# A change to a kernel

A Trainium2 kernel in Tile for eight cores. Each change is traced through the code before it is run; then its result is given, and at the end why.

## The inputs

From the reference program:

~~~python
D_MODEL = 1024
BATCH = 1
SEQ = 256
DEPTH = 2
D_MIX = D_MODEL
NSA_HEADS = 8
NSA_KV_GROUPS = 2
NSA_HEAD_DIM = 64
NSA_REP = NSA_HEADS // NSA_KV_GROUPS
CMP_BLOCK = 32
CMP_STRIDE = 16
CMP_HIDDEN = 128
SEL_BLOCK = 64
SEL_TOPN = 16
WINDOW = 512
Q_BLOCK = 128
HG_HEADS = 4
HG_DK = 128
HG_DV = 128
HG_CHUNK = 64
D_FF = 2816
ROPE_THETA = 10000.0
EPS = 1e-6
NEG = -1e30
NSA_Q_COLS = NSA_HEADS * NSA_HEAD_DIM
NSA_KV_COLS = NSA_KV_GROUPS * NSA_HEAD_DIM
NSA_GATE_COLS = 3 * NSA_HEADS
HG_K_COLS = HG_HEADS * HG_DK
HG_V_COLS = HG_HEADS * HG_DV
N_IN = NSA_Q_COLS + 6 * NSA_KV_COLS + NSA_GATE_COLS + 2 * HG_K_COLS + 2 * HG_V_COLS
kernel_name = "nsa_hgrn2_macaron_hybrid"
_first_inputs = setup_float32
_narrow_inputs = setup_float32
~~~

The reference program's inputs, by name, type and shape, before any split over the cores:

~~~text
x: bfloat16 [1, 256, 1024]
ffn1_norm: bfloat16 [2, 1024]
ffn1_w_gate: bfloat16 [2, 1024, 2816]
ffn1_w_up: bfloat16 [2, 1024, 2816]
ffn1_w_down: bfloat16 [2, 2816, 1024]
mix_norm: bfloat16 [2, 1024]
w_in: bfloat16 [2, 1024, 3352]
q_norm: bfloat16 [2, 64]
k_norm: bfloat16 [2, 3, 64]
cmp_pos: bfloat16 [2, 2, 32, 64]
cmp_w1: bfloat16 [2, 2, 32, 64, 128]
cmp_w2: bfloat16 [2, 2, 128, 64]
hgrn_lb_logits: bfloat16 [2, 512]
hgrn_out_norm: bfloat16 [2, 128]
w_out: bfloat16 [2, 1024, 1024]
ffn2_norm: bfloat16 [2, 1024]
ffn2_w_gate: bfloat16 [2, 1024, 2816]
ffn2_w_up: bfloat16 [2, 1024, 2816]
ffn2_w_down: bfloat16 [2, 2816, 1024]
~~~

## The kernel

This version passes the check below. Parts that the changes do not touch are left out, as marked.

~~~python
import math
import numpy as np
import ml_dtypes
import concourse.bass as bass
from concourse import mybir
ALU = mybir.AluOpType
ACTF = mybir.ActivationFunctionType
AX = mybir.AxisListType
F32 = mybir.dt.float32
F16 = mybir.dt.float16
BF = mybir.dt.bfloat16
I16 = mybir.dt.int16
# ... lines 13 to 16 left out
ZMIN = -44.0
# ... lines 18 to 24 left out
def make_consts():
    t = np.arange(128)
    ident = np.eye(128)
# ... lines 28 to 71 left out
class Ev:
    def __init__(self):
        self.t = None
class Sched:
# ... lines 76 to 82 left out
        self.end = 0.0
        self.n = 0
        self.fill = None
    def spawn(self, gen, prio, t=None):
        end = self.end
        th = dict(g=gen, p=prio, t=self.end if t is None else t, e=None, n=self.n)
        self.n += 1
        self.threads.append(th)
        self._advance(th)
        self.end = end
# ... lines 93 to 110 left out
    def run(self):
        while self.threads:
            best = None
            for th in self.threads:
# ... lines 115 to 120 left out
                else:
                    eng, c, a, f = r
                    s = max(th["t"] + (self.lat if th["e"] not in (None, eng) else 0.06), self.free.get(eng, 0.0))
                    if a:
                        s = self._bank_time(a, s)
                        if s is None:
                            continue
                    key = (s, th["p"], th["n"])
                if best is None or key < best[0]:
                    best = (key, th, s)
            assert best is not None, [t["r"] for t in self.threads]
            _, th, s = best
            r = th["r"]
            if r[0] == "W":
                th["t"] = s
                th["e"] = "W"
                self.end = s
# ... lines 138 to 145 stand in the diff
                self._settle(s)
                self.banks -= a
                if f:
                    self.pending.append((s + c, f))
            self._advance(th)
# ... lines 151 to 162 left out
def P(c, a=0, f=0):
    return ("P", c, a, f)
def A(c, f=0):
    return ("A", c, 0, f)
def D(c, f=0):
# ... lines 168 to 173 stand in the diff
    return ("AT", t)
def W_(ev):
    return ("W", ev)
# ... lines 177 to 183 stand in the diff
    dcb = nc.inline_tensor(cbn, name="cbf")
    dcs = nc.inline_tensor(csn, name="ccs")
    pid = nc.sync.partition_id()
    grp = pid // 4
    hh = pid // 2
    par = pid % 2
    S = Sched()
    from contextlib import ExitStack
    with ExitStack() as st:
        cp = st.enter_context(tc.sbuf_pool(name="const", bufs=1))
        wp = st.enter_context(tc.sbuf_pool(name="wts", bufs=1))
        sp = st.enter_context(tc.sbuf_pool(name="work", bufs=1))
        xp = st.enter_context(tc.sbuf_pool(name="xch", bufs=2))
        pp = st.enter_context(tc.psum_pool(name="ps", bufs=7))
        def bank(nm="b"):
            return pp.tile([128, 512], F32, name=nm, tag="b")
        SC.preload_act_table_set("natural_log_exp_and_others")
        zt = cp.tile([128, 512], BF, name="zt")
        V.memset(zt[:], 0.0)
        warm = pp.tile([128, 512], F32, name="warm", tag="warm", bufs=1)
        def fill(n):
            for _ in range(n):
                PE.matmul(warm[:], lhsT=zt[:, 0:128], rhs=zt[:], start=True, stop=True)
        S.fill = fill
        stream = []
        clock = [1.0]
        def ld(dst, src, cost, most=4.5):
            d = SP.dma_start(out=dst, in_=src)
            cost = max(cost, 0.4)
            j, held = len(stream) - 1, cost
            while j >= 0 and held + stream[j][1] <= most and len(stream) - j < 7:
                held += stream[j][1]
                j -= 1
            j = min(j, len(stream) - 2)
            if j >= 0:
                tc.add_manual_dep(
                    d.ins,
                    stream[j][0].ins.name,
                    mybir.DependencyInfo(mybir.DependencyClass.Sync, mybir.DependencyReason.DATA),
                    reason="stream",
                )
            stream.append((d, cost))
            clock[0] = max(clock[0], S.end) + 1.05 * cost
            return clock[0] + 2.2
        cb = cp.tile([128, 128 * 4 + 34], BF, name="cb")
        SC.dma_start(out=cb[:], in_=dcb[:, :])
        rowsA = cp.tile([32, 128], BF, name="rowsA")
        rowsB = cp.tile([32, 128], BF, name="rowsB")
        V.memset(rowsA[:], 0.0)
        V.memset(rowsB[:], 1.0)
        SC.dma_start(out=rowsA[0:8, :], in_=ins["ffn1_norm"][0].rearrange("(k p) -> k p", p=128))
        xt = cp.tile([128, 2, 1024], BF, name="xt")
        t_x = [ld(xt[:, a, :], ins["x"][0, 128 * a : 128 * a + 128, :], 0.78) for a in range(2)]
        identb, bones, causal = cb[:, 0:128], cb[:, 128:256], cb[:, 256:384]
# ... lines 238 to 244 stand in the diff
        ident = cp.tile([128, 128], F16, name="identh")
        cc3 = cp.tile([128, 3], F32, name="cc3")
        V.memset(onesh[:], 1.0)
        V.memset(cc3[:, 0:1], EPS)
        V.memset(cc3[:, 1:2], math.log(16.0))
# ... lines 250 to 259 stand in the diff
            ld(wg[:, 0:4, :], g3[:, 0:4, :], 1.1)
            tt.append(ld(wg[:, 4:8, :], g3[:, 4:8, :], 1.1))
            ld(wu[:, 0:4, :], u3[:, 0:4, :], 1.1)
# ... lines 263 to 269 stand in the diff
        lmask = cmt[:, 1152:1792]
        cst = cp.tile([128, 640], F16, name="cst")
        cosf, sinf, rotm = cst[:, 0:256], cst[:, 256:512], cst[:, 512:640]
        def load_mix(l):
            w = {}
            wi = ins["w_in"][l].rearrange("(k p) c -> p k c", p=128)
            DD = w["D"] = wp.tile([128, 8, 512], BF, name=f"wD{l}")
# ... lines 277 to 301 stand in the diff
                for h in range(2):
                    w["tc"] = ld(
                        w1[64 * c : 64 * c + 64, 16 * h : 16 * h + 16, :],
                        ins["cmp_w1"][l, c, 16 * h : 16 * h + 16].rearrange("l d e -> d l e"),
                        1.46,
                    )
            w["W2"] = wp.tile([128, 2, 64], BF, name=f"w2{l}")
            ld(w["W2"][:], ins["cmp_w2"][l].rearrange("c e d -> e c d"), 0.18)
            w["O"] = wp.tile([128, 1024], BF, name=f"wO{l}")
            ld(w["O"][0:64, :], ins["w_out"][l][bass.ds(pid * 64, 64), :], 0.4)
            w["to"] = ld(w["O"][64:128, :], ins["w_out"][l][bass.ds(pid * 64 + 512, 64), :], 0.4)
            return w
        W = {}
        W["ffn1", 0] = load_ffn("ffn1", 0)
        xo = cp.tile([128, 2, 128], BF, name="xo")
        ld(xo[:], ins["x"][0].rearrange("(a p) d -> p a d", p=128)[:, :, bass.ds(pid * 128, 128)], 0.36)
        rowsC = cp.tile([32, 128], BF, name="rowsC")
        V.memset(rowsC[:], 0.0)
# ... lines 320 to 330 stand in the diff
            t_lg = ld(lgr[:, l, :], ins["hgrn_lb_logits"][l : l + 1, bass.ds(hh * 128, 128)].broadcast_to([128, 128]), 0.18)
        W["ffn2", 0] = load_ffn("ffn2", 0)
        cols = cp.tile([128, 32], F32, name="cols")
        gfull = cols[:, 0:8]
        lbc = cp.tile([128, 4], F32, name="lbc")
        lbr = cp.tile([128, 3, 128], F32, name="lbr")
        omlb = lbc[:, 3:4]
        lbrow, omlbrow = lbr[:, 1, :], lbr[:, 2, :]
        def own_gain(n, l):
            i = {"ffn1": 8, "mix": 10, "ffn2": 12}[n] + l
            return cols[:, i : i + 1]
        def rows_in(rows, c0, n):
            ps = bank()
            PE.matmul(ps[:, 0:32], lhsT=rows[:], rhs=identb[0:32, 0:32], start=True, stop=True)
            yield D(0.08, f=1)
            V.tensor_copy(cols[:, c0 : c0 + n], ps[:, 0:n])
        ev = {}
        def E_(k):
            if k not in ev:
                ev[k] = Ev()
            return ev[k]
        def done(k):
            E_(k).t = S.end
# ... lines 354 to 357 left out
            V.tensor_copy(w["D"][:, :, 64:128], w["D"][:, :, 0:64])
            done(("dup", l))
        def prep_mix(l):
# ... lines 361 to 379 left out
            yield P(0.1, a=1)
            ps = bank()
            PE.matmul(ps[:, 0:32], lhsT=w["pos"][:], rhs=identb[0:32, 0:32], start=True, stop=True)
            yield D(0.1, f=1)
            posT = cp.tile([128, 32], BF, name=f"posT{l}")
            V.tensor_copy(posT[:], ps[:, 0:32])
            yield P(0.8, a=2)
            pb = [bank(), bank()]
            for i in range(32):
                for c in range(2):
                    h = slice(64 * c, 64 * c + 64)
# ... lines 391 to 394 left out
                        start=i == 0,
                        stop=i == 31,
                    )
            w["cb"] = cp.tile([128, 2], F32, name=f"cbias{l}")
            yield D(0.15, f=2)
# ... lines 400 to 425 stand in the diff
            w["ksw"] = cp.tile([128, 256], F16, name=f"ksw{l}")
            w["gl"] = cp.tile([128, 2, 16], F16, name=f"gl{l}")
            w["kcT"] = cp.tile([64, 16], F16, name=f"kcT{l}")
            w["V"] = [cp.tile([128, 256], F16, name=f"V{l}{h}") for h in range(2)]
        def wt(shape, dt, nm, a, bufs=1):
            return sp.tile(shape, dt, name=f"{nm}{a}", tag=f"{nm}{a}", bufs=bufs)
        xs = [None, None]
        def bc(ap, n):
            return ap.unsqueeze(1).to_broadcast([ap.shape[0], n, 128])
        def v3(ap, n):
            return ap.rearrange("p (n f) -> p n f", n=n)
        def own_cols():
            yield AT(t_rc)
            yield P(0.1, a=1)
            yield from rows_in(rowsC, 8, 6)
            yield P(0.2, a=1)
            ps = bank()
            for a in range(2):
                PE.matmul(ps[:, 128 * a : 128 * a + 128], lhsT=xo[:, a, :], rhs=identb, start=True, stop=True)
            for a in range(2):
                yield D(0.2, f=a)
# ... lines 447 to 453 stand in the diff
            yield A(0.19)
            act(r[:, 0:1], ssx, ACTF.Ln, bias=epsc, scale=1.0 / 1024)
            yield A(0.19)
            act(r[:, 1:2], r[:, 0:1], ACTF.Exp, bias=ln16c, scale=-0.5)
            R["rc"] = r[:, 1:2]
            R["erc"].t = S.end
            yield D(0.17)
            dg = wt([128, 128], F16, "rdiag", a)
            V.tensor_scalar(dg[:], identb, r[:, 1:2], None, ALU.mult)
            yield P(0.1, a=1)
            ps = bank()
            PE.matmul(ps[:, 0:128], lhsT=onesh[:], rhs=dg[:], start=True, stop=True)
            yield A(0.16, f=1)
            rb = wt([128, 128], F32, "rbc", a)
            act(rb[:], ps[:, 0:128], ACTF.Copy)
            R["rb"] = rb
            R["erb"].t = S.end
        def start_rstd(a, ssx):
            R = dict(erc=Ev(), erb=Ev())
            S.spawn(rstd(a, ssx, R), a)
            return R
        def first_inputs(a):
# ... lines 476 to 487 left out
            xa = xi[:].bitcast(F16)
            for q in range(2):
                yield P(0.4, a=1)
                ps = bank()
                for j in range(4):
                    k = 4 * q + j
                    PE.matmul(
                        ps[:, 128 * j : 128 * j + 128],
                        lhsT=xt[:, a, 128 * k : 128 * k + 128],
                        rhs=identb,
# ... lines 498 to 501 left out
                V.scalar_tensor_tensor(
                    xa[:, 4 * q : 4 * q + 4, 0:128],
                    v3(ps[:], 4),
                    1.0 / 16,
                    gfull[:, 4 * q : 4 * q + 4].unsqueeze(2).to_broadcast([128, 4, 128]),
                    ALU.mult,
                    ALU.mult,
                )
            return xa, ss[:]
        def ffn(n, l, a, xa, ssx):
# ... lines 512 to 637 stand in the diff
                SP.dma_start(out=outs[0][0, 128 * a : 128 * a + 128, :], in_=of[:].rearrange("p r f -> p (r f)"))
                return None
            payi = xp.tile([128, 130], I16, name=f"pay{a}")
            pay = payi[:].bitcast(F16)
            sq = wt([128, 128], BF, "sq", a)
# ... lines 643 to 653 stand in the diff
            yield D(0.07, f=1)
            V.tensor_copy(payi[:].bitcast(F32)[:, 64:65], ps2[:, 0:1])
            yield W_(ep)
            yield G()
            xi = xp.tile([128, 8, 130], I16, name=f"xall{a}")
            xa = xi[:].bitcast(F16)
            gather(xi[:], payi[:], f"ag{a}", dict(repeat="R p f -> S p R f"))
            yield L(wire())
# ... lines 662 to 664 left out
            return xa, ss[:]
        def mixer(l, a, xa, ssx):
            w = W["mix", l]
            R = start_rstd(a, ssx)
            t0 = 128 * a
            K = t0 + 128
            nt = K // 128
            n0, nn = (0, 7) if a == 0 else (7, 8)
            N = n0 + nn
            B = {}
            key = lambda s: ("m", l, a, s)
            vt = w["V"][a]
            Z = wt([128, 452], F16, "Z", a)
            sg = wt([128, 452], F16, "sg", a)
            P_ = wt([128, 528], F16, "P", a)
# ... lines 680 to 682 left out
            PT = wt([128, 4, 128], F16, "PT", a)
# ... lines 684 to 687 left out
            def hg():
                yield W_(E_(key("p4")))
                yield W_(R["erb"])
                rb, rc = R["rb"], R["rc"]
                Zc = wt([128, 452], F16, "Zc", a)
                yield D(0.33, f=1)
                V.tensor_tensor(v3(Z[:, 0:256], 2), v3(B["p4"][:, 0:256], 2), bc(rb[:], 2), ALU.mult)
                yield D(0.1)
                V.tensor_scalar(Zc[:, 0:128], Z[:, 0:128], ZMIN, None, ALU.max)
                yield D(0.1)
# ... lines 698 to 712 stand in the diff
                act(Lx[:, 0:451], Zc[:, 0:451], ACTF.Exp, scale=-1.0)
                yield A(0.47)
                act(Lx[:, 0:451], Lx[:, 0:451], ACTF.Ln, bias=1.0)
                elx = Ev()
                elx.t = S.end
                S.spawn(vcopy(), a + 2)
                lf = wt([128, 128], F16, "lf", a)
                def sig():
                    yield A(0.47)
                    act(sg[:, 0:451], Lx[:, 0:451], ACTF.Exp, scale=-1.0)
                    done(key("sg"))
                    yield D(0.14)
                    qk = wt([128, 2, 128], F16, "qk", a)
                    V.tensor_tensor(qk[:, 0, :], Zc[:, 0:128], sg[:, 0:128], ALU.mult)
                    B["q"] = qk[:, 0, :]
                    if l == 0:
                        B["k"] = sg[:, 128:256]
                    else:
                        yield D(0.17)
# ... lines 732 to 740 stand in the diff
                if l == 0:
                    yield D(0.2)
                    V.scalar_tensor_tensor(lf[:], Lx[:, 256:384], -1.0, Z[:, 256:384], ALU.mult, ALU.min)
                    S.spawn(sig(), a + 1)
                    yield D(0.1)
                    V.tensor_scalar(lf[:], lf[:], FLOOR, None, ALU.max)
                else:
                    yield W_(E_(("lb", 1)))
                    ls = wt([128, 128], F32, "ls", a)
                    yield D(0.2)
                    V.scalar_tensor_tensor(ls[:], Lx[:, 256:384], -1.0, Z[:, 256:384], ALU.mult, ALU.min)
                    S.spawn(sig(), a + 1)
                    yield A(0.2)
                    act(ls[:], ls[:], ACTF.Exp)
# ... lines 755 to 757 left out
                    V.tensor_tensor(ls[:], ls[:], lbrow, ALU.add)
# ... lines 759 to 871 left out
                V.scalar_tensor_tensor(ogt[:], po[:, 0:64], on[:, 1:2], B["gs"][:], ALU.mult, ALU.mult)
                done(key("ogt"))
            def nsa():
                yield W_(E_(key("p3")))
                yield W_(R["erb"])
                rb = R["rb"]
                p3 = B["p3"]
                qn = wt([128, 3, 128], F16, "qn", a)
                q2 = wt([128, 3, 128], BF, "q2", a)
# ... lines 881 to 884 left out
                ers = Ev()
                def vpart():
                    yield D(0.2, f=1)
                    V.tensor_tensor(
                        w["kv"][64:128, t0 : t0 + 128], p3[64:128, 256:384], rb[64:128, :], ALU.mult
                    )
                    done(key("vc"))
                yield A(0.51)
                act(qn[:].rearrange("p a b -> p (a b)"), p3[:, 0:384], ACTF.Copy)
                S.spawn(vpart(), a + 1)
                dE = wt([128, 128], BF, "dE", a)
# ... lines 896 to 901 stand in the diff
                    PE.matmul(pss[:, 0:384], lhsT=ones_b[:], rhs=bc(dE[:], 3), start=False, stop=True)
                    yield A(0.46, f=1)
                    act(lnv[:], pss[:, 0:384], ACTF.Ln, bias=eps2c, scale=1.0 / 64)
                    yield A(0.41)
                    act(rs[:].rearrange("p a b -> p (a b)"), lnv[:], ACTF.Exp, scale=-0.5)
                    ers.t = S.end
# ... lines 908 to 913 stand in the diff
                V.tensor_tensor(t2[:], qn[:], bc(sinf[:, t0 : t0 + 128], 3), ALU.mult)
                yield W_(E_(("rope", l)))
                yield P(6 * MM, a=1)
                py = bank()
# ... lines 918 to 924 left out
                done(key("kcd"))
                yield D(0.2)
                V.tensor_tensor(qT[:], py[:, 0:128], rs[:, 0, :], ALU.mult)
                done(key("qT"))
                S.spawn(cmp(), a)
                yield D(0.2, f=1)
                V.tensor_tensor(w["ksw"][:, t0 : t0 + 128], py[:, 128:256], rs[:, 1, :], ALU.mult)
                done(key("ksw"))
# ... lines 933 to 935 left out
                for j in range(2):
# ... lines 937 to 940 left out
                    PE.matmul(sb[j][:, K - 128 : K], lhsT=identb, rhs=causal, start=False, stop=True)
                for j in range(2):
                    yield D(0.06 + 0.14 * nt)
                    V.reduce_max(mx[:, j : j + 1], sb[j][:, 0:K], axis=AX.X, negate=True)
                for j in range(2):
                    yield A(0.24 + 0.11 * nt, f=1)
                    act(
                        P_[:, K * j : K * j + K],
                        sb[j][:, 0:K],
                        ACTF.Exp,
                        bias=mx[:, j : j + 1],
                        accum_out=den[:, j : j + 1],
                    )
                yield W_(E_(key("sg")))
                yield D(0.09)
                V.reciprocal(den[:, 0:2], den[:, 0:2])
                yield D(0.07)
                V.tensor_tensor(den[:, 0:2], den[:, 0:2], sg[:, 449:451], ALU.mult)
# ... lines 959 to 978 stand in the diff
                    yield W_(E_(("m", l, 0, "kcd")))
                yield W_(E_(key("vc")))
                if a == 1:
                    yield W_(E_(("m", l, 0, "vc")))
                yield P(1.6, a=2)
                ph = [bank(), bank()]
                for i in range(32):
                    for c in range(2):
                        h = slice(64 * c, 64 * c + 64)
# ... lines 988 to 1034 left out
                yield A(0.24, f=1)
                act(P_[:, 512 : 512 + N], sc[:, 0:N], ACTF.Exp, bias=mx[:, 2:3], accum_out=den[:, 2:3])
                yield W_(E_(key("sg")))
                yield D(0.09)
                V.reciprocal(den[:, 2:3], den[:, 2:3])
                yield D(0.07)
                V.tensor_tensor(den[:, 2:3], den[:, 2:3], sg[:, 448:449], ALU.mult)
# ... lines 1042 to 1045 left out
                V.tensor_scalar(dg[:, 2, :], ident[:], den[:, 2:3], None, ALU.mult)
                yield P(0.06, a=1)
                pt2 = bank()
                PE.matmul(pt2[0:N, 0:128], lhsT=P_[:, 512 : 512 + N], rhs=dg[:, 2, :], start=True, stop=True)
                yield A(0.16, f=1)
                act(PTc[0:N, :], pt2[0:N, 0:128], ACTF.Copy)
# ... lines 1052 to 1058 stand in the diff
                    B["p4"] = bank()
                wl = w["D"][:, :, 384:512] if i == 0 else w["T"][:, :, 256:384]
                for k in range(8):
                    PE.matmul(
                        B["p4"][:, 128 * i : 128 * i + 128],
                        lhsT=wl[:, k, :],
                        rhs=xa[:, k, 0:128],
                        start=k == 0,
# ... lines 1067 to 1082 stand in the diff
                yield P(8 * MM, a=1 if i == 0 else 0)
                if i == 0:
                    B["p3"] = bank()
                for k in range(8):
                    PE.matmul(
                        B["p3"][:, 128 * i : 128 * i + 128],
                        lhsT=w["D"][:, k, 128 * i : 128 * i + 128],
                        rhs=xa[:, k, 0:128],
                        start=k == 0,
# ... lines 1092 to 1098 stand in the diff
                yield W_(E_(("m", l, 0, "V")))
            yield W_(E_(key("ogt")))
            yield P(0.06 * (2 * nt + 2), a=1)
            pc = bank()
            steps = [(w["V"][i], 64 * j, PT[:, nt * j + i, :]) for j in range(2) for i in range(nt)]
            for i, (vv, o, r) in enumerate(steps):
                PE.matmul(pc[0:64, 0:128], lhsT=vv[:, o : o + 64], rhs=r, start=i == 0, stop=False)
            PE.matmul(pc[0:64, 0:128], lhsT=vcm[0:N, :], rhs=PTc[0:N, :], start=False, stop=True)
            PE.matmul(pc[64:128, 0:128], lhsT=ogt[:], rhs=ident[:], start=True, stop=True)
            yield D(0.2, f=1)
# ... lines 1109 to 1119 stand in the diff
                        rhs=cat[:],
                        start=True,
# ... lines 1122 to 1128 stand in the diff
        for l in range(2):
            stages += [("ffn1", l, ("mix", l)), ("mix", l, ("ffn2", l)), ("ffn2", l, ("ffn1", l + 1) if l == 0 else None)]
        def half(a):
            if a == 1:
                yield AT(t_x[1])
            cur = yield from first_inputs(a)
            for n, l, nxt in stages:
                xa, ssx = cur
                if n == "mix":
                    part = yield from mixer(l, a, xa, ssx)
                    fac = 16.0
                else:
                    part = yield from ffn(n, l, a, xa, ssx)
                    fac = 8.0
                done((n, l, a, "done"))
                cur = yield from exchange(a, part, fac, own_gain(*nxt) if nxt else None)
        def later():
            yield W_(E_(("ffn1", 0, 1, "done")))
            W["ffn1", 1] = load_ffn("ffn1", 1)
            W["mix", 1] = load_mix(1)
            alloc_mix(1)
            S.spawn(dup(1), 5)
            S.spawn(prep_mix(1), 6)
            yield W_(E_(("ffn2", 0, 1, "done")))
            W["ffn2", 1] = load_ffn("ffn2", 1)
        alloc_mix(0)
        ET = mybir.EngineType
        with tc.manual_schedule(engines={ET.PE, ET.Activation, ET.DVE}):
            S.end = 0.0
            S.spawn(half(0), 0, t=0.0)
            S.spawn(half(1), 1, t=0.0)
# ... lines 1160 to 1164 stand in the diff
~~~

## The check

Each version is built for the chip and then run in the instruction-level simulator with its race detector on. The run must end, and the outputs must be finite and agree with the reference within bounds. A version can fail by a data race, a semaphore race, a deadlock, NaN or inf, wrong values, a read of memory that it has not written, or a refusal by the build. The simulator fills memory that was never written with NaN and refuses most reads of bytes that still belong to an earlier tile. Tile gives a tile its slot at its first write; tiles of one tag take their slots in the order in which the code first writes them, while other ready work may be reordered; a deadlock over slots is found when the kernel is built. The race detector takes semaphore waits and drains, with what follows from them, as order. Queue order serves between TensorE's matmuls and transposes, except in the row-tile case below; on another engine it does not order a compute instruction's write after an earlier compute instruction's read, whatever the distance. It also counts as data races, when nothing orders them, two engines on one PSUM bank and 32-partition quadrant, reads included; two matmuls from different row tiles of one tiling mode into one bank and quadrant; and two Pool instructions in which different Q7 cores both read or both write the same 16 partitions, the cores being counted from each operand's start partition. A wait on an engine's compute instruction covers its earlier compute instructions. Most reads of SBUF or PSUM bytes last written under another tensor's name are refused, padding included.

## Change 1, to the kernel above

~~~diff
--- before.py
+++ after.py
@@ -138,8 +138,8 @@
             else:
                 eng, c, a, f = r
                 gap = s - self.free.get("P", 0.0)
-                if eng == "P" and self.fill and gap > 0.5:
-                    self.fill(int(0.5 * gap / 0.22))
+                if eng == "P" and self.fill and gap > 0.4:
+                    self.fill(int(0.8 * gap / 0.24))
                 self.now, self.end = s, s + c
                 self.free[eng] = s + c
                 th["t"], th["e"] = s + c, eng
@@ -168,6 +168,8 @@
     return ("D", c, 0, f)
 def G():
     return ("G", 0.05, 0, 0)
+def Q(c):
+    return ("Q", c, 0, 0)
 def L(t):
     return ("L", t)
 def AT(t):
@@ -177,7 +179,7 @@
 MM = 0.06
 def kernel(tc, ins, outs):
     nc = tc.nc
-    V, SC, PE, SP = nc.vector, nc.scalar, nc.tensor, nc.sync
+    V, SC, PE, SP, GP = nc.vector, nc.scalar, nc.tensor, nc.sync, nc.gpsimd
     act = SC.activation
     cmn, cbn, csn = make_consts()
     dcm = nc.inline_tensor(cmn, name="cmask")
@@ -238,7 +240,8 @@
         cmask = cb[:, 384:416]
         oneb, validc = cb[:, 416:417], cb[:, 417:418]
         idE = cb[:, 418:546]
-        identf = cp.tile([128, 128], F32, name="identf")
+        idf8 = cp.tile([128, 128], F32, name="idf8")
+        idf16 = cp.tile([128, 128], F32, name="idf16")
         onesh = cp.tile([128, 128], F16, name="onesh")
         ones_b = cp.tile([128, 128], BF, name="onesb")
         V.memset(ones_b[:], 1.0)
@@ -250,10 +253,16 @@
         V.memset(cc3[:, 2:3], EPS * EPS / 256)
         eps2c = cc3[:, 2:3]
         epsc, ln16c = cc3[:, 0:1], cc3[:, 1:2]
+        wbuf = []
+        for i in range(2):
+            wg = wp.tile([128, 8, 352], BF, name=f"wg{i}")
+            wu = wp.tile([128, 8, 352], BF, name=f"wu{i}")
+            wd = wp.tile([128, 3, 1024], BF, name=f"wd{i}")
+            wbuf.append((wg, wu, wd))
+        GP.memset(wbuf[0][2][0:32, 2, :], 0.0)
+        GP.memset(wbuf[1][2][0:32, 2, :], 0.0)
         def load_ffn(n, l):
-            wg = wp.tile([128, 8, 352], BF, name=f"wg{n}{l}", tag="wg", bufs=2)
-            wu = wp.tile([128, 8, 352], BF, name=f"wu{n}{l}", tag="wu", bufs=2)
-            wd = wp.tile([128, 3, 1024], BF, name=f"wd{n}{l}", tag="wd", bufs=2)
+            wg, wu, wd = wbuf[0 if n == "ffn1" else 1]
             g3 = ins[n + "_w_gate"][l].rearrange("(k p) c -> p k c", p=128)
             u3 = ins[n + "_w_up"][l].rearrange("(k p) c -> p k c", p=128)
             tt = []
@@ -263,7 +272,7 @@
             tt.append(ld(wu[:, 4:8, :], u3[:, 4:8, :], 1.1))
             ld(wd[:, 0, :], ins[n + "_w_down"][l][0:128], 0.8)
             ld(wd[:, 1, :], ins[n + "_w_down"][l][128:256], 0.8)
-            tt.append(ld(wd[0:96, 2, :], ins[n + "_w_down"][l][256:352], 0.6))
+            tt.append(ld(wd[32:128, 2, :], ins[n + "_w_down"][l][256:352], 0.6))
             return wg, wu, wd, tt
         cmt = cp.tile([128, 1152 + 640], F16, name="cmt")
         mcat = cmt[:, 0:1152]
@@ -277,25 +286,31 @@
             T = w["T"] = wp.tile([128, 8, 452], BF, name=f"wT{l}")
             def lw(dst, off, n):
                 return ld(dst, wi[:, :, bass.ds(off, n)], 0.73 if n < 128 else 1.46)
-            lw(DD[:, :, 384:512], hh * 128 + 1304, 128)
-            w["t4"] = lw(T[:, :, 256:384], hh * 128 + 1816, 128)
+            lw(T[:, :, 256:384], hh * 128 + 1816, 128)
             lw(T[:, :, 384:448], pid * 64 + 2840, 64)
             lw(T[:, :, 448:451], pid * 3 + 1280, 3)
-            lw(T[:, :, 0:64], grp * 64 + 896, 64)
-            lw(T[:, :, 64:128], grp * 64 + 1152, 64)
-            lw(T[:, :, 128:192], pid * 64 + 2328, 64)
-            w["t5"] = lw(T[:, :, 192:256], pid * 64 - par * 128 + 2392, 64)
+            w["t5a"] = w["t4"] = lw(DD[:, :, 384:512], hh * 128 + 1304, 128)
             w["tq"] = lw(DD[:, :, 0:64], pid * 64, 64)
             lw(DD[:, :, 128:192], grp * 64 + 768, 64)
             lw(DD[:, :, 192:256], grp * 64 + 1024, 64)
             lw(DD[:, :, 256:320], grp * 64 + 512, 64)
             w["t3"] = lw(DD[:, :, 320:384], grp * 64 + 640, 64)
+            lw(T[:, :, 0:64], grp * 64 + 896, 64)
+            lw(T[:, :, 64:128], grp * 64 + 1152, 64)
+            lw(T[:, :, 128:192], pid * 64 + 2328, 64)
+            w["t5"] = lw(T[:, :, 192:256], pid * 64 - par * 128 + 2392, 64)
             w["pos"] = wp.tile([32, 128], BF, name=f"pos{l}")
             ld(w["pos"][:].rearrange("l (c d) -> l c d", c=2), ins["cmp_pos"][l].rearrange("c l d -> l c d"), 0.05)
             if l == 0:
                 w["ts"] = ld(cst[:], dcs[:, :], 0.5)
                 ld(cmt[:, 0:1152], dcm[:, 0:1152], 0.9)
                 w["tm"] = ld(cmt[:, 1152:1792], dcm[:, 1152:1792], 0.5)
+                for h in range(2):
+                    o = slice(64 * h, 64 * h + 64)
+                    ld(rowsB[0:2, o], ins["q_norm"][:, :], 0.02)
+                    ld(rowsB[2:4, o], ins["k_norm"][:, 1 + h, :], 0.02)
+                    ld(rowsB[4:6, o], ins["k_norm"][:, 0, :], 0.02)
+                ld(rowsB[8:10, 64:128], ins["hgrn_out_norm"][:, bass.ds(par * 64, 64)], 0.02)
                 w["tB"] = ld(rowsB[6:8, :], ins["hgrn_lb_logits"][:, bass.ds(hh * 128, 128)], 0.02)
             w1 = w["W1"] = wp.tile([128, 32, 128], BF, name=f"w1{l}")
             for c in range(2):
@@ -320,11 +335,6 @@
         ld(rowsC[0:2, :], ins["ffn1_norm"][:, bass.ds(pid * 128, 128)], 0.02)
         ld(rowsC[2:4, :], ins["mix_norm"][:, bass.ds(pid * 128, 128)], 0.02)
         t_rc = ld(rowsC[4:6, :], ins["ffn2_norm"][:, bass.ds(pid * 128, 128)], 0.02)
-        for h in range(2):
-            SC.dma_start(out=rowsB[0:2, 64 * h : 64 * h + 64], in_=ins["q_norm"][:, :])
-            SC.dma_start(out=rowsB[2:4, 64 * h : 64 * h + 64], in_=ins["k_norm"][:, 1 + h, :])
-            SC.dma_start(out=rowsB[4:6, 64 * h : 64 * h + 64], in_=ins["k_norm"][:, 0, :])
-        SC.dma_start(out=rowsB[8:10, 64:128], in_=ins["hgrn_out_norm"][:, bass.ds(SC.partition_id() % 2 * 64, 64)])
         W["mix", 0] = load_mix(0)
         lgr = cp.tile([128, 2, 128], BF, name="lgr")
         for l in range(2):
@@ -400,26 +410,28 @@
             for c in range(2):
                 V.tensor_copy(w["cb"][:, c : c + 1], pb[c][:, 0:1])
             done(("prep", l))
-            if l == 1:
-                yield D(0.1)
-                V.tensor_tensor(lbc[:, 0:1], cols[:, 20:21], cols[:, 21:22], ALU.subtract)
-                yield A(0.2)
-                act(lbc[:, 1:2], lbc[:, 0:1], ACTF.Exp)
-                yield D(0.3)
-                V.tensor_scalar(lbc[:, 1:2], lbc[:, 1:2], 1.0, None, ALU.add)
-                V.reciprocal(lbc[:, 2:3], lbc[:, 1:2])
-                V.tensor_scalar(lbc[:, 3:4], lbc[:, 2:3], -1.0, 1.0, ALU.mult, ALU.add)
-                yield D(0.2)
-                V.tensor_tensor(lbr[:, 0, :], lgr[:, 0, :], lgr[:, 1, :], ALU.subtract)
-                yield A(0.3)
-                act(lbr[:, 0, :], lbr[:, 0, :], ACTF.Exp)
-                yield D(0.2)
-                V.tensor_scalar(lbr[:, 0, :], lbr[:, 0, :], 1.0, None, ALU.add)
-                yield D(0.8)
-                V.reciprocal(lbr[:, 1, :], lbr[:, 0, :])
-                yield D(0.2)
-                V.tensor_scalar(lbr[:, 2, :], lbr[:, 1, :], -1.0, 1.0, ALU.mult, ALU.add)
-            done(("lb", l))
+        def prep_lb():
+            yield W_(E_(("rope", 0)))
+            yield AT(t_lg + 1.0)
+            yield D(0.1)
+            V.tensor_tensor(lbc[:, 0:1], cols[:, 20:21], cols[:, 21:22], ALU.subtract)
+            yield A(0.2)
+            act(lbc[:, 1:2], lbc[:, 0:1], ACTF.Exp)
+            yield D(0.3)
+            V.tensor_scalar(lbc[:, 1:2], lbc[:, 1:2], 1.0, None, ALU.add)
+            V.reciprocal(lbc[:, 2:3], lbc[:, 1:2])
+            V.tensor_scalar(lbc[:, 3:4], lbc[:, 2:3], -1.0, 1.0, ALU.mult, ALU.add)
+            yield D(0.2)
+            V.tensor_tensor(lbr[:, 0, :], lgr[:, 0, :], lgr[:, 1, :], ALU.subtract)
+            yield A(0.3)
+            act(lbr[:, 0, :], lbr[:, 0, :], ACTF.Exp)
+            yield D(0.2)
+            V.tensor_scalar(lbr[:, 0, :], lbr[:, 0, :], 1.0, None, ALU.add)
+            yield D(0.8)
+            V.reciprocal(lbr[:, 1, :], lbr[:, 0, :])
+            yield D(0.2)
+            V.tensor_scalar(lbr[:, 2, :], lbr[:, 1, :], -1.0, 1.0, ALU.mult, ALU.add)
+            done(("lb", 1))
         def alloc_mix(l):
             w = W["mix", l]
             w["kv"] = cp.tile([128, 256], F16, name=f"kv{l}")
@@ -447,7 +459,9 @@
                 xs[a] = wt([128, 128], F32, "xs", a, bufs=2)
                 V.tensor_copy(xs[a][:], ps[:, 128 * a : 128 * a + 128])
             yield D(0.2)
-            V.tensor_copy(identf[:], identb)
+            yield D(0.3)
+            V.tensor_scalar(idf8[:], identb, 1.0 / 8, None, ALU.mult)
+            V.tensor_scalar(idf16[:], identb, 1.0 / 16, None, ALU.mult)
             done("own")
         def rstd(a, ssx, R):
             r = wt([128, 2], F32, "rcol", a)
@@ -512,126 +526,122 @@
             wg, wu, wd, tt = W[n, l]
             R = start_rstd(a, ssx)
             hT = wt([128, 3, 128], F16, "hT", a)
-            yield AT(tt[0])
-            groups = ((0, 1), (2,))
-            for gi, fs in enumerate(groups):
-                m = len(fs)
-                pn = 128 if gi == 0 else 96
-                pg = None
-                for wi_, w in enumerate((wg, wu)):
-                    if wi_ == 1 and gi == 0:
-                        yield AT(tt[1])
-                    for i, f in enumerate(fs):
-                        yield P(8 * MM, a=1 if (wi_ == 0 and i == 0) else 0)
-                        if pg is None:
-                            pg = bank()
-                        for k in range(8):
-                            PE.matmul(
-                                pg[0:pn, 128 * (wi_ * m + i) : 128 * (wi_ * m + i + 1)],
-                                lhsT=w[:, k, 128 * f : 128 * f + pn],
-                                rhs=xa[:, k, 0:128],
-                                start=k == 0,
-                                stop=k == 7,
-                            )
-                S.spawn(act_group(n, l, a, gi, m, pn, pg, R, hT, fs), a)
+            offs = (0, 128, 224)
+            bk = []
+            for wi_, w in enumerate((wg, wu)):
+                yield AT(tt[wi_])
+                for f in range(3):
+                    yield P(8 * MM, a=1 if f == 0 else 0)
+                    if f == 0:
+                        bk.append(bank())
+                    for k in range(8):
+                        PE.matmul(
+                            bk[wi_][:, 128 * f : 128 * f + 128],
+                            lhsT=w[:, k, offs[f] : offs[f] + 128],
+                            rhs=xa[:, k, 0:128],
+                            start=k == 0,
+                            stop=k == 7,
+                        )
+                if wi_ == 0:
+                    eu = Ev()
+                    ez = Ev()
+                    S.spawn(ffn_act(n, l, a, bk[0], R, hT, ez, eu), a)
+                else:
+                    S.spawn(ffn_up(a, bk[1], R, ez, eu), a)
             part = xp.tile([128, 8, 128], F16, name=f"part{a}")
-            yield W_(E_((n, l, a, "h", 0)))
-            yield W_(E_((n, l, a, "h", 1)))
+            yield W_(E_((n, l, a, "h")))
             yield AT(tt[2])
-            for q in range(2):
-                ps = None
-                for j in range(4):
-                    d = 4 * q + j
-                    yield P(3 * MM, a=1 if j == 0 else 0)
-                    if j == 0:
-                        ps = bank()
+            for q in range(4):
+                yield P(6 * MM, a=1)
+                ps = bank()
+                for j in range(2):
+                    d = 2 * q + j
                     for f in range(3):
-                        kn = 128 if f < 2 else 96
                         PE.matmul(
                             ps[:, 128 * j : 128 * j + 128],
-                            lhsT=wd[0:kn, f, 128 * d : 128 * d + 128],
-                            rhs=hT[0:kn, f, :],
+                            lhsT=wd[:, f, 128 * d : 128 * d + 128],
+                            rhs=hT[:, f, :],
                             start=f == 0,
                             stop=f == 2,
                         )
                 S.spawn(copy_part(part, ps, q, None, (n, l, a, "part")), a)
-            for q in range(2):
+            for q in range(4):
                 yield W_(E_((n, l, a, "part", q)))
-            done((n, l, a, "parts"))
             return part
         def copy_part(part, ps, q, scale, key):
-            if q == 0:
-                yield A(0.48, f=1)
-                act(part[:, 0:4, :], v3(ps[:], 4), ACTF.Copy, scale=scale or 1.0)
+            o = part[:, 2 * q : 2 * q + 2, :]
+            if q % 2 == 0:
+                yield A(0.27, f=1)
+                act(o, v3(ps[:, 0:256], 2), ACTF.Copy, scale=scale or 1.0)
             else:
-                yield D(0.6, f=1)
+                yield D(0.33, f=1)
                 if scale:
-                    V.tensor_scalar(part[:, 4:8, :], v3(ps[:], 4), scale, None, ALU.mult)
+                    V.tensor_scalar(o, v3(ps[:, 0:256], 2), scale, None, ALU.mult)
                 else:
-                    V.tensor_copy(part[:, 4:8, :], v3(ps[:], 4))
+                    V.tensor_copy(o, v3(ps[:, 0:256], 2))
             done(key + (q,))
-        def act_group(n, l, a, gi, m, pn, ps, R, hT, fs):
+        def ffn_act(n, l, a, ps, R, hT, ez, eu):
+            z = ez.z = wt([128, 3, 128], F16, "z", a)
+            zc = wt([128, 3, 128], F16, "zc", a)
+            e = wt([128, 3, 128], F32, "e", a)
+            s = wt([128, 3, 128], F16, "s", a)
             yield W_(R["erb"])
-            rb = R["rb"]
-            z = wt([128, m, 128], F16, f"z{m}", a)
-            zc = wt([128, m, 128], F16, f"zc{m}", a)
-            u = wt([128, m, 128], F16, f"u{m}", a)
-            e = wt([128, m, 128], F32, f"e{m}", a)
-            s = wt([128, m, 128], F16, f"s{m}", a)
-            b = bc(rb[0:pn, :], m)
-            yield D(0.06 + 0.14 * m)
-            V.tensor_tensor(z[0:pn], v3(ps[0:pn, 0 : 128 * m], m), b, ALU.mult)
-            yield D(0.06 + 0.04 * m)
-            V.tensor_scalar(zc[0:pn], z[0:pn], ZMIN, None, ALU.max)
-            eu = Ev()
-            def up():
-                yield D(0.06 + 0.14 * m, f=1)
-                V.scalar_tensor_tensor(
-                    u[0:pn], v3(ps[0:pn, 128 * m : 256 * m], m), 1.0 / 16, b, ALU.mult, ALU.mult
-                )
-                yield D(0.06 + 0.07 * m)
-                V.tensor_tensor(u[0:pn], u[0:pn], z[0:pn], ALU.mult)
-                eu.t = S.end
-            S.spawn(up(), a)
-            yield A(0.09 + 0.11 * m)
-            act(e[0:pn], zc[0:pn], ACTF.Exp, scale=-1.0)
-            yield A(0.09 + 0.11 * m)
-            act(e[0:pn], e[0:pn], ACTF.Ln, bias=1.0)
-            yield A(0.09 + 0.11 * m)
-            act(s[0:pn], e[0:pn], ACTF.Exp, scale=-1.0)
+            yield D(0.47, f=1)
+            V.tensor_tensor(z[:], v3(ps[:, 0:384], 3), bc(R["rb"][:], 3), ALU.mult)
+            ez.t = S.end
+            yield D(0.17)
+            V.tensor_scalar(zc[:], z[:], ZMIN, None, ALU.max)
+            yield A(0.42)
+            act(e[:], zc[:], ACTF.Exp, scale=-1.0)
+            yield A(0.42)
+            act(e[:], e[:], ACTF.Ln, bias=1.0)
+            yield A(0.42)
+            act(s[:], e[:], ACTF.Exp, scale=-1.0)
             yield W_(eu)
-            yield D(0.06 + 0.07 * m)
-            V.tensor_tensor(hT[0:pn, fs[0] : fs[0] + m, :], u[0:pn], s[0:pn], ALU.mult)
-            done((n, l, a, "h", gi))
+            yield D(0.27)
+            V.tensor_tensor(hT[:], eu.u[:], s[:], ALU.mult)
+            done((n, l, a, "h"))
+        def ffn_up(a, ps, R, ez, eu):
+            yield W_(R["erb"])
+            u = eu.u = wt([128, 3, 128], F16, "u", a)
+            yield D(0.47, f=1)
+            V.scalar_tensor_tensor(u[:], v3(ps[:, 0:384], 3), 1.0 / 16, bc(R["rb"][:], 3), ALU.mult, ALU.mult)
+            yield W_(ez)
+            yield D(0.27)
+            V.tensor_tensor(u[:], u[:], ez.z[:], ALU.mult)
+            eu.t = S.end
         def gather(dst, src, inc_stream, pat):
             with tc.collective(replica_groups=RG, shared_outs=[dst], sems=1, stream=inc_stream) as cc:
                 (recv,) = cc.sems
                 inc = cc.remote_dma_broadcast_einops(dst, src, remote_sem=recv, **pat)
                 cc.wait_inc(recv, inc, acquire=[dst])
         def wire():
-            return 2.3 if S.end > clock[0] else 3.5
+            return 2.1 if S.end > clock[0] else 3.5
         def exchange(a, part, factor, gain):
             yield G()
             rec = xp.tile([128, 8, 128], F16, name=f"rec{a}", tag=f"rec{a}")
             gather(rec[:], part[:], f"rs{a}", dict(rearrange="R p S f -> S p R f"))
-            yield L(wire())
+            t_rec = S.end + wire()
             if xs[a] is None:
                 yield W_(E_("own"))
-            yield P(8 * MM, a=1)
+            idf = idf8 if factor == 8.0 else idf16
+            yield P(0.3, a=1)
             ps = bank()
+            if gain is None:
+                PE.matmul(ps[:, 0:128], lhsT=xs[a][:], rhs=idf[:], start=True, stop=False)
+            else:
+                PE.matmul(ps[:, 0:128], lhsT=idf[:], rhs=xs[a][:], start=True, stop=False)
+            yield AT(t_rec)
+            yield P(8 * MM)
             for r in range(8):
-                PE.matmul(ps[:, 0:128], lhsT=ident[:], rhs=rec[:, r, :], start=r == 0, stop=r == 7)
-            yield D(0.2, f=1)
-            xn = wt([128, 128], F32, "xs", a, bufs=2)
-            V.scalar_tensor_tensor(xn[:], ps[:, 0:128], factor, xs[a][:], ALU.mult, ALU.add)
-            xs[a] = xn
+                if gain is None:
+                    PE.matmul(ps[:, 0:128], lhsT=rec[:, r, :], rhs=ident[:], start=False, stop=r == 7)
+                else:
+                    PE.matmul(ps[:, 0:128], lhsT=ident[:], rhs=rec[:, r, :], start=False, stop=r == 7)
             if gain is None:
-                yield P(0.3, a=1)
-                ps2 = bank()
-                PE.matmul(ps2[:, 0:128], lhsT=xn[:], rhs=identf[:], start=True, stop=True)
                 yield D(0.2, f=1)
                 pay = xp.tile([128, 128], BF, name=f"payf{a}", bufs=1)
-                V.tensor_copy(pay[:], ps2[:, 0:128])
+                V.tensor_scalar(pay[:], ps[:, 0:128], factor, None, ALU.mult)
                 yield G()
                 of = xp.tile([128, 8, 128], BF, name=f"outf{a}", tag=f"rec{a}")
                 gather(of[:], pay[:], f"ag{a}", dict(repeat="R p f -> S p R f"))
@@ -643,11 +653,15 @@
             ep = Ev()
             def scale():
                 yield D(0.2)
-                V.tensor_scalar(pay[:, 0:128], xn[:], gain, 1.0 / 16, ALU.mult, ALU.mult)
+                V.tensor_scalar(pay[:, 0:128], ps[:, 0:128], gain, factor / 16, ALU.mult, ALU.mult)
                 ep.t = S.end
+                yield D(0.2, f=1)
+                xn = wt([128, 128], F32, "xs", a, bufs=2)
+                V.tensor_scalar(xn[:], ps[:, 0:128], factor, None, ALU.mult)
+                xs[a] = xn
             S.spawn(scale(), a)
             yield A(0.2)
-            act(sq[:], xn[:], ACTF.Square)
+            act(sq[:], ps[:, 0:128], ACTF.Square, scale=factor)
             yield P(0.06, a=1)
             ps2 = bank()
             PE.matmul(ps2[:, 0:1], lhsT=sq[:], rhs=oneb, start=True, stop=True)
@@ -698,15 +712,16 @@
                 V.tensor_scalar(Zc[:, 128:256], Z[:, 128:256], -1.0, ZMIN, ALU.mult, ALU.max)
                 yield W_(E_(key("p5")))
                 yield D(0.26)
-                V.tensor_scalar(Zc[:, 256:451], B["p5"][:, 256:451], rc, ZMIN, ALU.mult, ALU.max)
+                V.tensor_scalar(Zc[:, 256:451], B["p5"][:, 0:195], rc, ZMIN, ALU.mult, ALU.max)
                 def zh():
-                    yield A(0.17)
-                    act(Z[:, 256:384], B["p5"][:, 256:384], ACTF.Copy, scale=rc)
+                    yield A(0.17, f=1)
+                    act(Z[:, 256:384], B["p5"][:, 0:128], ACTF.Copy, scale=rc)
                     done(key("zh"))
                 S.spawn(zh(), a + 1)
                 def vcopy():
+                    yield W_(E_(key("p6")))
                     yield A(0.36, f=1)
-                    act(vt[:], B["p5"][:, 0:256], ACTF.Copy, scale=rc)
+                    act(vt[:], B["p6"][:, 0:256], ACTF.Copy, scale=rc)
                     done(key("V"))
                 Lx = wt([128, 452], F32, "L", a)
                 yield A(0.47)
@@ -732,9 +747,9 @@
                         V.tensor_scalar(qk[:, 1, :], sg[:, 128:256], omlb, None, ALU.mult)
                         B["k"] = qk[:, 1, :]
                     done(key("qk"))
-                    yield D(0.1)
+                    yield Q(0.3)
                     gs = wt([128, 64], F16, "gs", a)
-                    V.tensor_tensor(gs[:], Zc[:, 384:448], sg[:, 384:448], ALU.mult)
+                    GP.tensor_tensor(gs[:], Zc[:, 384:448], sg[:, 384:448], ALU.mult)
                     B["gs"] = gs
                     done(key("gs"))
                 yield W_(E_(key("zh")))
@@ -896,6 +911,7 @@
                 def norm():
                     yield D(0.27)
                     V.tensor_tensor(q2[:], qn[:], qn[:], ALU.mult)
+                    yield W_(E_(key("dE")))
                     yield P(0.35, a=1)
                     pss = bank()
                     PE.matmul(pss[:, 0:384], lhsT=bones, rhs=q2[:].rearrange("p a b -> p (a b)"), start=True, stop=False)
@@ -908,6 +924,7 @@
                 S.spawn(norm(), a)
                 yield A(0.2)
                 act(dE[:], idE, ACTF.Copy, scale=ssx)
+                done(key("dE"))
                 yield D(0.27)
                 V.tensor_tensor(t1[:], qn[:], bc(cosf[:, t0 : t0 + 128], 3), ALU.mult)
                 yield D(0.27)
@@ -959,20 +976,27 @@
                 for j in range(2):
                     yield D(0.17)
                     V.tensor_scalar(dg[:, j, :], ident[:], den[:, j : j + 1], None, ALU.mult)
-                yield P(2 * nt * MM, a=1)
-                pt1 = bank()
-                for j in range(2):
+                def ptj(j):
+                    yield P(nt * MM, a=1)
+                    pt1 = bank()
                     for i in range(nt):
                         PE.matmul(
-                            pt1[:, 128 * (nt * j + i) : 128 * (nt * j + i) + 128],
+                            pt1[:, 128 * i : 128 * i + 128],
                             lhsT=P_[:, K * j + 128 * i : K * j + 128 * i + 128],
                             rhs=dg[:, j, :],
                             start=True,
                             stop=True,
                         )
-                yield D(0.06 + 0.28 * nt, f=1)
-                V.tensor_copy(PT[:, 0 : 2 * nt, :], v3(pt1[:, 0 : 256 * nt], 2 * nt))
-                done(key("PT"))
+                    o, x = PT[:, nt * j : nt * j + nt, :], v3(pt1[:, 0 : 128 * nt], nt)
+                    if j == 0:
+                        yield D(0.06 + 0.14 * nt, f=1)
+                        V.tensor_copy(o, x)
+                    else:
+                        yield A(0.06 + 0.11 * nt, f=1)
+                        act(o, x, ACTF.Copy)
+                    done(key(("PT", j)))
+                for j in range(2):
+                    S.spawn(ptj(j), a)
             def cmp():
                 yield W_(E_(("prep", l)))
                 if a == 1:
@@ -1052,7 +1076,14 @@
                 done(key("PTc"))
             S.spawn(hg(), a)
             S.spawn(nsa(), a)
-            yield AT(w["t4"])
+            yield AT(w["t5a"])
+            yield P(8 * 0.09, a=1)
+            B["p5"] = bank()
+            for k in range(8):
+                PE.matmul(
+                    B["p5"][:, 0:195], lhsT=xa[:, k, 0:128], rhs=w["T"][:, k, 256:451], start=k == 0, stop=k == 7
+                )
+            done(key("p5"))
             for i in range(2):
                 yield P(8 * MM, a=1 - i)
                 if i == 0:
@@ -1067,16 +1098,6 @@
                         stop=k == 7,
                     )
             done(key("p4"))
-            yield AT(w["t5"])
-            for i in range(2):
-                yield P(4 * 0.2, a=1 - i)
-                if i == 0:
-                    B["p5"] = bank()
-                for k in range(4 * i, 4 * i + 4):
-                    PE.matmul(
-                        B["p5"][:, 0:451], lhsT=xa[:, k, 0:128], rhs=w["T"][:, k, 0:451], start=k == 0, stop=k == 7
-                    )
-            done(key("p5"))
             yield AT(w["t3"])
             yield W_(E_(("dup", l)))
             for i in range(3):
@@ -1092,7 +1113,18 @@
                         stop=k == 7,
                     )
             done(key("p3"))
-            yield W_(E_(key("PT")))
+            yield AT(w["t5"])
+            for i in range(2):
+                yield P(4 * 0.11, a=1 - i)
+                if i == 0:
+                    B["p6"] = bank()
+                for k in range(4 * i, 4 * i + 4):
+                    PE.matmul(
+                        B["p6"][:, 0:256], lhsT=xa[:, k, 0:128], rhs=w["T"][:, k, 0:256], start=k == 0, stop=k == 7
+                    )
+            done(key("p6"))
+            yield W_(E_(key(("PT", 0))))
+            yield W_(E_(key(("PT", 1))))
             yield W_(E_(key("PTc")))
             yield W_(E_(key("V")))
             if a == 1:
@@ -1109,11 +1141,11 @@
             cat = wt([128, 128], F16, "cat", a)
             V.tensor_scalar(cat[:], pc[:, 0:128], cols[:, 22 + l : 23 + l], None, ALU.mult)
             part = xp.tile([128, 8, 128], F16, name=f"part{a}")
-            for q in range(2):
-                yield P(4 * MM, a=1)
+            for q in range(4):
+                yield P(2 * MM, a=1)
                 ps = bank()
-                for j in range(4):
-                    d = 4 * q + j
+                for j in range(2):
+                    d = 2 * q + j
                     PE.matmul(
                         ps[:, 128 * j : 128 * j + 128],
                         lhsT=w["O"][:, 128 * d : 128 * d + 128],
@@ -1122,7 +1154,7 @@
                         stop=True,
                     )
                 S.spawn(copy_part(part, ps, q, 1.0 / 16, key("part")), a)
-            for q in range(2):
+            for q in range(4):
                 yield W_(E_(key("part") + (q,)))
             return part
         stages = []
@@ -1160,5 +1192,6 @@
             S.spawn(own_cols(), 2, t=0.0)
             S.spawn(dup(0), 5, t=0.0)
             S.spawn(prep_mix(0), 6, t=0.0)
+            S.spawn(prep_lb(), 8, t=0.0)
             S.spawn(later(), 7, t=0.0)
             S.run()
~~~

### Trace

1. The diff, in order.
 - Sched filler: threshold and count of dummy matmuls into `warm`.
 - `Q(c)`: a scheduler cost for engine "Q"; `GP = nc.gpsimd`.
 - `identf` becomes `idf8` and `idf16` (F32).
 - `load_ffn`: the rotating tags wg/wu/wd become two fixed sets; `wd[0:32, 2, :]` is zeroed by GP; the last w_down rows go to partitions 32:128.
 - `load_mix`: load order; the `rowsB` loads move here from the SC queue.
 - `prep_lb` is split out of `prep_mix`.
 - `own_cols` writes `idf8`, `idf16`.
 - `ffn`: three 128-wide column groups at 0, 128, 224; gate and up in separate banks; K=128 down product; four `copy_part`.
 - `exchange`: residual folded into PSUM; `xn`, `pay` and `sq` read `ps`.
 - `mixer`: `p5` split into `p5` and `p6`; `gs` on GP; `dE` event; PT in two; four part pieces.

2. Filler. gap 0.45 gives `int(0.8*0.45/0.24)` = 1 matmul, gap 2 gives 6. All go to `warm`, its own tag with one buffer, with `start=True`. No reader of `warm` is printed. The change is one of count only.

3. FFN columns. `offs = (0, 128, 224)`: group 2 covers columns 224..351, inside 352. hT[p, 2, :] holds hidden 224+p. For p = 0..31 that is 224..255, already held in group 1 at partitions 96..127. `wd[32:128, 2, :]` receives rows 256..351, so partition p holds row 224+p for p ≥ 32, and partitions 0..31 are zero. The duplicates multiply zero, and hT there is finite since the group 1 copies are. Each hidden row counts once, and 96 rows match 96 partitions.

4. Who keeps the zeros? `GP.memset(wbuf[i][2][0:32, 2, :], 0.0)` is a bf16 SBUF write, legal on Pool, from partition 0. Later loads write `wd[:, 0, :]`, `wd[:, 1, :]` and `wd[32:128, 2, :]`, never those bytes. PE's read depends on the memset through tile tracking. Two memsets on different tiles: can they be "both write the same 16 partitions by different cores"? Both start at partition 0, so core k serves the same 16 partitions in each. That closes.

5. Weight reuse. ffn1 layer 1 is loaded into wbuf[0] by `later()` after ("ffn1",0,1,"done"), emitted after both halves' matmuls of ffn1 layer 0 in trace order? `half(0)` is the earlier half by priority, but done is set for a=1 only. If a=0 emitted its reads after the load, it would read layer 1 weights. With t_x[1] later and priority 1, half 1 finishing ffn1 first is not expected. A load over a live tile waits for readers as WAR, which Tile tracks on one tile. ffn2 layer 1 uses wbuf[1] after ("ffn2",0,1,"done"). The order in the table ffn1_0, ffn2_0, ffn1_1, ffn2_1 alternates the buffers the same way.

6. Space. Fixed sets hold the same bytes as tags with two buffers. Growth: `idf16` 512 bytes per partition, and z/zc/u/s/e become one set of 3 instead of m=2 plus m=1: equal. Skipped.

7. `rowsB` loads. V memsets all to 1.0 first; then SP loads rows 0..5 by halves, 8:10 from column 64, 6:8 last. `par * 64` uses SP's `pid`, whereas the SC version needed SC's own; `ld` uses SP, so the register engine matches. `w["tB"]` is now the last of them. The stream dependency in `ld` takes `j` at most `len-2`; small costs become 0.4. The consumer is in an omitted part (rows_in(rowsB...)) and Tile orders it by the tile itself. Values are the same.

8. `prep_lb`. It waits on ("rope", 0) and uses cols[:, 20:22] and lgr. Is cols 20.. written before ("rope",0)? Rows_in for rowsB at c0 = 14 would put rows 6, 7 at columns 20, 21 and `hgrn_out_norm` rows 8, 9 at 22, 23, as `cols[:, 22 + l : 23 + l]` agrees. The write is in an omitted part of `prep_mix`; "rope" in layer 0 derives from q/k norms in the same columns, so it follows that write. `lgr` tiles are written by `ld` in program text before the threads. `done(("lb",1))` is set once; ("lb",0) has no printed waiter. `t_lg` is the last loop value. Reads of `lbrow` come in l=1 after `W_(E_(("lb",1)))`. `omlb` in `sig()` is read for l=1 too, spawned after that wait. Closed.

9. FFN banks. bk[0] is one bank with three accumulation groups of 8, run one after another at columns 0, 128, 256. `start=True` of group f=1 clears the bank's bits, but f=0 is already finished. PE in order. Reading: `ffn_act` is spawned after all three groups; it reads bk[0] once, D with f=1; `ffn_up` reads bk[1] once with f=1. Could the scheduler's count of 7 banks be wrong? Each `a=1` matches one `f=1`: gate 1/1, up 1/1, down 4/4.

10. Events in ffn. `eu` and `ez` are created at wi_==0 and kept for wi_==1. `ffn_act` sets `ez.z` at its first advance, in spawn: `_advance` runs the generator to the first yield, `W_(R["erb"])`, so z exists. `eu.u` is assigned in `ffn_up` after erb and before eu.t, and read after `W_(eu)`. `ez.t` is set after z's write. A z tile with bufs=1: the next ffn's z first write waits for the earlier releases, all emitted earlier. Closed.

11. `exchange` arithmetic. First matmul: `lhsT=idf, rhs=xs` gives xs/factor; then sum of rec; times factor gives xs + factor·sum, as before. factor 16 uses idf16 (1/16 exact). For gain None: `lhsT=xs, rhs=idf` gives xs.T/factor and `lhsT=rec, rhs=ident` gives rec.T, matching the old transpose. `start=True` once, `stop` on r=7. Dtypes: F32 then F16 matmuls into one F32 group; both operands of each matmul agree. Does anything else start a group in that bank between? The bank is a private tile; no.

12. Readers of `ps`: ScalarE Square, VectorE `pay`, VectorE `xn`. ScalarE and VectorE in one bank could collide. The language rule is that same-bank pairs of two engines within a tensor are serialised by Tile, reads included, so the pair is ordered. The bank's scheduler release `f=1` sits on the xn step; Square is yielded as A(0.2) after `S.spawn(scale())`. Could xn with f=1 be emitted before Square, so that a later bank() takes the slot before Square is traced? Then a release is generated from all accessors, and Square would still be an accessor; the next tile's first write would come before Square in the code only if the count let it. Sequence by times: PE end t; pay on D about t+0.06, 0.2 long; Square on A about t+lat; xn starts after pay plus 0.06. Square starts first unless ACT is busy. If ACT is busy longer, a release is pending at xn's end and an eighth bank may be traced ahead of Square. With 7 slots, the new bank's write would wait on Square, while Square sits behind it only on ACT, in ACT order, independent of PE unless an ACT instruction emitted between needs that bank. Square follows earlier ACT work that does not need the later bank in most schedules; such a cycle remains a possibility, not something printed numbers establish. The same holds for `p5`: `zh` has f=1 on A, while Zc's read precedes it in emission; it closes there.

13. `xs` rotation: bufs=2, `xn` is written in `scale`, after an exchange that reads the old xs by PE. `xs[a] = xn` is set in the spawned thread; the next exchange reads xs[a] far later, after a gather and a whole stage. Closed.

14. Mixer p5. Columns: `w["T"][:, k, 256:451]` gives 195; old 256:384 is now 0:128, 384:451 is 128:195. Zc[:, 256:451] receives 0:195. p6 is `T[0:256]`; vcopy waits for p6 and its tile, read with f=1; `vt` as before. `t5a` is the DD 384:512 load, later than T's 256:451 loads; p4 uses the same and T[256:384]. `w["t4"]` is kept as an alias. Bank counts: p5 1/1, p6 1/1. In `hg` the Z tile: columns 256:384 by zh, unchanged.

15. `gs` on GP: `GP.tensor_tensor` on Zc and sg, F16 SBUF operands, all SBUF, no PSUM, legal. Zc is 452 wide, columns 384:448 written by V, sg 0:451 by ACT; both emitted before. Adjacent Pool instructions: gs of half 0 and half 1 start at partition 0, same cores. Pool also runs the collectives' triggers, which are not partition operands there. "Q" differs from G's queue in the cost model only, and `B["gs"]` is read in `hg` after key("gs") or by tile order. The DVE/GpSimd port lock costs time only.

16. `dE` event: `norm` now yields at W_(dE) before the PE matmul; `done(key("dE"))` follows the act. It only delays emission. `ptj`: pt1 of nt*128 columns, PT[:, nt*j + i] as before; two engines read separate banks; the final steps use PT after both events.

17. Four parts: `copy_part` reads columns 0:256 and writes part[:, 2q:2q+2, :], q=0..3 covering 8. `part` in xp has bufs=2. ACT writes and V writes are disjoint. The mixer's key tuple `key("part") + (q,)` matches both sides.

18. Weighing. No certain fault appears on the printed lines. The riskiest new access is Square and xn on `ps` from two engines with the bank counted free at xn; Tile's bank serialisation and the release over all accessors close it for data, leaving a narrow build-time slot cycle. The forecast is a pass.

Verdict before the run: it passes the check (chance of passing: 72 in 100).

### Result

The version passed the check.

## Why change 1 passed

A near version read memory that it had not written, or went out of bounds:

~~~text
concourse.bass_interp.WorkerFailure: Worker process crashed during simulation: 1 (exit code 1), 2 (exit code 1), 3 (exit code 1), 4 (exit code 1), 5 (exit code 1), 6 (exit code 1), 7 (exit code 1), 8 (exit code 1)
Worker 1 raised RuntimeError: Attempt to read data for sbuf tensor dE1_870 (id: 150) accessed memory that's uninitialized
(The other workers' errors are in this exception's `raised`, and on stderr.)
~~~

From that version to this one:

~~~diff
--- before.py
+++ after.py
@@ -912,4 +912,5 @@
                     yield D(0.27)
                     V.tensor_tensor(q2[:], qn[:], qn[:], ALU.mult)
+                    yield W_(E_(key("dE")))
                     yield P(0.35, a=1)
                     pss = bank()
@@ -924,4 +925,5 @@
                 yield A(0.2)
                 act(dE[:], idE, ACTF.Copy, scale=ssx)
+                done(key("dE"))
                 yield D(0.27)
                 V.tensor_tensor(t1[:], qn[:], bc(cosf[:, t0 : t0 + 128], 3), ALU.mult)
~~~

The easiest place to break was emission order around `dE`. In `nsa()`, `S.spawn(norm(), a)` comes before `act(dE[:], idE, ACTF.Copy, scale=ssx)`, and `norm()` reads the tile in `PE.matmul(pss[:, 0:384], lhsT=ones_b[:], rhs=bc(dE[:], 3), start=False, stop=True)`. The Sched runs threads by estimated time, so the read can be emitted before the write. Tile derives dependencies from the instructions traced so far; a read traced first has no earlier write to wait for.

The line that keeps it right is `yield W_(E_(key("dE")))` before the matmul's `yield P(0.35, a=1)`, released by `done(key("dE"))` directly after the act.

The near version lacks exactly these two lines, and worker 1 reports a read of uninitialized `dE1_870`. The name `dE1` fits `wt([128, 128], BF, "dE", a)` with a = 1, so the reader is the `ones_b` matmul of half 1: it is the only printed read of `dE`, and the two lines that order it after the act remove the fault. The old code had no such wait; its timing estimates evidently put the act first. This change moves the p3 and p5 work, the copies and the costs, so that order had to be stated. The deciding rule comes from the code's Sched and the message.

On a chip. No chip run of this version is shown, and a pass in the simulator leaves that open.

The trace in hindsight. Right forecast, but the main risk was passed over. Step 16 says the event "only delays emission"; in fact it makes the write of `dE` precede its read in the trace, without which the near version fails. Step 18 calls Square and xn on `ps` the riskiest access; the near run points to `dE`. Step 5 says that done "is set for a=1 only"; `half(a)` sets it for each half, and it is `later()` that waits for half 1's alone. Step 5 also takes half 1 finishing ffn1 first as not expected; that rests on estimated times. Step 8 rests on left-out lines for `cols`. Step 12's slot cycle stayed a guess; the passing build shows it does not arise here. Step 3's columns and step 14's 195 recount correctly.

To carry over. Where a cost-driven scheduler decides the order in which threads emit instructions, check for each tile written in one thread and read in another that an event, or spawning the reader after the write, forces the write to be emitted first, especially when a change shifts the estimated times.
